# Four stacked sequence-mixing layers with gated projections and residual layer norms

A Trainium2 kernel in Tile, and a series of changes to it. Each change is traced through the code, then its result is given.

`Kernel` records a plan of weight units and callbacks for four layers over `T` = 256 tokens and `D` = 2048 features. Weights arrive by DMA in `raw` tiles and are split into a float32r high part and a remainder, and TensorE multiplies them with the transposed activations `xT` into PSUM, while side generators carry the attention and cell work between units. Where a layer ends in a layer norm, the last column group of its output projection is finished in the three parts of `PARTS`: `ln_part` adds the residual into `r`, and the statistics give the mean in `mv` and the reciprocal deviation in `lrstd`. `ln_pairs`, a generator advanced by `after_ln` and `chunked`, transposes `r` into the next layer's `xT` and spills `r` for the next residual. Accesses to each tile are tracked in code order, and the semaphores are derived from them.

## The inputs

The reference program's inputs, by name, type and shape:

~~~text
x: float32 [1, 256, 2048]
positions: int32 [1, 256]
mla_w_in: float32 [1, 2048, 3136]
mla_q_norm: float32 [1, 512]
mla_w_qb: float32 [1, 512, 3072]
mla_kv_norm: float32 [1, 512]
mla_w_kvb: float32 [1, 512, 4096]
mla_w_out: float32 [1, 2048, 2048]
ml_w_in: float32 [1, 2048, 8208]
ml_conv_w: float32 [1, 4, 2048]
ml_conv_b: float32 [1, 2048]
ml_gate_b: float32 [1, 16]
ml_head_norm: float32 [1, 2048]
ml_w_out: float32 [1, 2048, 2048]
ln_w: float32 [2, 2048]
ln_b: float32 [2, 2048]
a_norm_w_2: float32 [1, 2048]
a_w_in_2: float32 [1, 2048, 8192]
a_lb_logits_2: float32 [1, 2048]
a_out_norm_w_2: float32 [1, 2048]
a_w_out_2: float32 [1, 2048, 2048]
kv_norm_w_2: float32 [2048]
kv_w_2: float32 [2048, 4112]
kv_f_bias_2: float32 [16]
k_norm_w_2: float32 [128]
b_norm_w_2: float32 [1, 2048]
b_w_in_2: float32 [1, 2048, 4096]
b_q_norm_w_2: float32 [1, 128]
b_out_norm_w_2: float32 [1, 2048]
b_w_out_2: float32 [1, 2048, 2048]
~~~

## The kernel

This version passes the check below. Parts that the changes do not touch are left out, as marked.

~~~python
import math
from collections import deque
from contextlib import ExitStack
import numpy as np
import concourse.bass as bass
import concourse.tile as tile
from concourse import mybir
from concourse.masks import make_identity
F32 = mybir.dt.float32
F32R = mybir.dt.float32r
I32 = mybir.dt.int32
U32 = mybir.dt.uint32
AF = mybir.ActivationFunctionType
ALU = mybir.AluOpType
PSUM = bass.MemoryType.PSUM
D = 2048
T = 256
KT = D // 128
EPS = 1e-6
NEG = -1e30
ALPHA = 4.0 ** 0.25
HALF_BUFS = 6
WARM_UP = 3
RAW_BUFS = 4
HOLD = 3
XT_PIECES = 8
PARTS = ((0, 0, 512), (1, 0, 256), (1, 256, 256))
COLS = [
    ("mla_q_norm", 4), ("mla_kv_norm", 4), ("ml_conv_w", 64), ("ml_conv_b", 16),
    ("ml_head_norm", 16), ("a_norm_w_2", 16), ("a_lb_logits_2", 16), ("a_out_norm_w_2", 16),
    ("kv_norm_w_2", 16), ("b_norm_w_2", 16), ("b_out_norm_w_2", 16), ("k_norm_w_2", 1),
    ("b_q_norm_w_2", 1),
]
COL_AT = {}
_at = 0
for _n, _w in COLS:
    COL_AT[_n] = _at
    _at += _w
NCOLS = _at
def cut(start, widths):
    out = []
    for w in widths:
        out.append([(start, w)])
        start += w
    return out
def merged(t, h):
    v = t.rearrange("p s (a c b) -> p s a c b", c=2, b=h)[:, 0].copy()
    p, _, _, inner = [list(e) for e in v.ap]
    return bass.AP(tensor=v.tensor, offset=v.offset, ap=[p, [2 * h, 256 // h], [512 + h, 2], inner])
class Group:
    def __init__(self, kind, name, pieces, src, done, nk=2, k0=0, kts=16):
        self.kind, self.name, self.pieces, self.src, self.done = kind, name, pieces, src, done
        self.n = sum(w for _, w in pieces)
        self.nk, self.nd = nk, kts // nk
        self.k0 = k0
        self.psum = None
        self.part = None
# ... lines 58 to 80 left out
class Kernel:
    def __init__(self, nc, tc, d, layers=4):
        self.nc, self.tc, self.d = nc, tc, d
        self.layers = layers
        self.off = {}
        self.plan = []
        self.sides = deque()
        self.credit = 0.0
        self.cols = mla_groups()
    def unit(self, group, q):
        for dd in (2 * q, 2 * q + 1):
            self.plan.append(("unit", group, dd))
    def call(self, fn):
        self.plan.append(("call", fn))
    def whole(self, group):
        for q in range(group.nd // 2):
            self.unit(group, q)
    def load(self):
        u = self.n_loaded
        if u == len(self.units):
            return
        group, dd = self.units[u]
        name, nn = group.name, group.nk * group.n
        off = self.off.get(name, 0)
        self.off[name] = off + 128 * nn
        raw = self.raw_pool.tile([128, 1024], F32, name="raw", tag="raw")
        src = self.d[name][off : off + 128 * nn].rearrange("(p f) -> p f", p=128)
        if u < XT_PIECES:
            s = slice(u * 512, u * 512 + 512)
            self.nc.sync.dma_start(out=self.xraw[:, s], in_=self.d["xT"][:, s])
        for a, b in self.cuts(u, nn):
            self.nc.sync.dma_start(out=raw[:, a:b], in_=src[:, a:b])
        self.raws[u] = raw
        self.n_loaded += 1
    def cuts(self, u, n):
        return ((0, n // 2), (n // 2, n)) if u == 0 else ((0, n),)
    def split(self, u):
        group, dd = self.units[u]
        if u < XT_PIECES:
            self.split_xT(u)
        m = group.nk * group.n
        src = self.raws.pop(u)[:, :m]
        if group.part and group.nd - HOLD <= dd < group.nd - 1:
            hi, lo = (self.wt([128, 1024], n, HOLD - 1, F32R) for n in ("hold_hi", "hold_lo"))
        else:
            hi = self.hi_pool.tile([128, 1024], F32R, name="whi", tag="whi")
            lo = self.hi_pool.tile([128, 1024], F32R, name="wlo", tag="wlo")
# ... lines 128 to 134 left out
    def ensure_split(self, u):
        while self.n_split <= min(u, len(self.units) - 1):
            self.split(self.n_split)
            self.n_split += 1
    def matmuls(self, group, dd, hi, lo):
        nc = self.nc
        n, nk = group.n, group.nk
        if group.psum is None:
            if group.nk * group.n <= 128:
                group.psum = self.ps().unsqueeze(1)
            else:
                group.psum = self.acc_pool.tile([128, 2, 512], F32, name="acc", tag="acc")
# ... lines 147 to 151 left out
        def place(i):
            kk = dd * nk + i
            return group.k0 + kk, kk == 0, kk == last_kt
# ... lines 155 to 165 left out
        for i in range(nk):
            kt, first, last = place(i)
            for f in range((n + 127) // 128):
# ... lines 169 to 174 left out
                nc.tensor.matmul(out=o, lhsT=lw[:, i, c], rhs=xh[:, kt], start=False, stop=last,
                                 skip_group_check=True)
    def part_matmuls(self, o, group, dd, units, tt, at, w):
        nc = self.nc
        nk, n = group.nk, group.n
        xh, xl = group.src()
        t = slice(tt * 128, tt * 128 + 128)
        for q, (hi, lo) in enumerate(units):
            for i in range(nk):
# ... lines 184 to 189 left out
                nc.tensor.matmul(out=o, lhsT=xl[:, kt, t], rhs=h, start=False, stop=last)
    def part_unit(self, group, dd, cur):
        if group.psum is None:
            group.psum = [self.ps()[:, :w] for _, _, w in PARTS]
# ... lines 194 to 228 left out
    def side(self, gen, rate):
        self.sides.append([gen, rate])
    def step(self):
        try:
            next(self.sides[0][0])
        except StopIteration:
            self.sides.popleft()
    def tick(self):
        if not self.sides:
            self.credit = 0.0
            return
        self.credit += self.sides[0][1]
        while self.credit >= 1.0 and self.sides:
            self.step()
            self.credit -= 1.0
    def flush(self):
        while self.sides:
            self.step()
    def col(self, name, i=0, w=1):
        at = COL_AT[name] + i
        return self.colt[:, at : at + w]
    def ps(self):
        return self.ps_pool.tile([128, 512], F32, name="ps", tag="ps")
    def rstd(self, ss, n, w):
        nc = self.nc
        nc.vector.tensor_scalar(out=ss, in0=ss, scalar1=1.0 / n, scalar2=EPS, op0=ALU.mult, op1=ALU.add)
        nc.gpsimd.tensor_tensor(out=ss, in0=ss, in1=self.neghalf[:, :w], op=ALU.pow)
    def small(self, w, name):
        return self.sm_pool.tile([128, w], F32, name=name, tag=f"{name}{w}")
    def t_alloc(self):
        hi = self.t_pool.tile([128, KT, T], F32R, name="thi", tag="thi")
        lo = self.t_pool.tile([128, KT, T], F32R, name="tlo", tag="tlo")
        return hi, lo
    def evac_split(self, ps, dst, kt, w, cols=None):
        nc = self.nc
        hi, lo = dst
        if cols is None:
            oh = hi[:, kt : kt + w].rearrange("p a b -> p (a b)")
            ol = lo[:, kt : kt + w].rearrange("p a b -> p (a b)")
            nc.scalar.activation(out=oh, in_=ps, func=AF.Copy)
            nc.vector.tensor_tensor(out=ol, in0=ps, in1=oh.bitcast(F32), op=ALU.subtract)
            return
        for j in range(w):
            p = ps[:, j * 256 : j * 256 + 256]
            c = cols[:, j : j + 1]
            nc.scalar.activation(out=hi[:, kt + j], in_=p, func=AF.Copy, scale=c)
            nc.vector.scalar_tensor_tensor(
                out=lo[:, kt + j], in0=p, scalar=c, in1=hi[:, kt + j].bitcast(F32),
                op0=ALU.mult, op1=ALU.subtract,
            )
    def transpose(self, out, in_):
        self.nc.tensor.transpose(out, in_, self.ident)
    def transpose_pairs(self, src, w=2):
        p = self.ps()
        for j in range(w):
            for tt in range(2):
                self.transpose(p[:, j * 256 + tt * 128 : j * 256 + tt * 128 + 128],
                               src[:, tt, j * 128 : j * 128 + 128])
        return p[:, : w * 256]
    def to_T(self, src, dst, kt, cols=None):
        for b in range(2):
            p = self.transpose_pairs(src[:, :, b * 256 : b * 256 + 256])
            self.evac_split(p, dst, kt + 2 * b, 2, None if cols is None else cols[:, 2 * b : 2 * b + 2])
            yield
    def build(self):
        nc, tc = self.nc, self.tc
        with ExitStack() as es:
            def pool(name, bufs=1, **kw):
                return es.enter_context(tc.tile_pool(name=name, bufs=bufs, **kw))
# ... lines 298 to 308 left out
            self.spill = nc.dram_tensor("spill", (T, D), F32, kind="Internal").ap().rearrange(
# ... lines 310 to 320 left out
    def open_work(self, *names):
        self.close_work()
        self.work = ExitStack()
        self.w_pool = self.work.enter_context(self.tc.tile_pool(name="work", bufs=1))
    def close_work(self):
        if self.work is not None:
            self.work.close()
            self.work = None
    def wt(self, shape, name, bufs=1, dtype=F32, tag=None):
        return self.w_pool.tile(shape, dtype, name=name, tag=tag or name, bufs=bufs)
    def params(self):
        nc, c = self.nc, self.c_pool
        self.colt = c.tile([128, NCOLS], F32, name="cols")
        nc.gpsimd.dma_start(out=self.colt, in_=self.d["cols"])
        self.rowb = c.tile([128, 64], F32, name="rowb")
        nc.gpsimd.dma_start(out=self.rowb, in_=self.d["rows"].to_broadcast([128, 64]))
        self.pos = c.tile([128, 2], I32, name="pos")
        nc.gpsimd.dma_start(out=self.pos, in_=self.d["pos"])
        self.posf = c.tile([128, 2], F32, name="posf")
        self.cos2 = c.tile([128, 2, 64], F32, name="cos2")
        self.sin2 = c.tile([128, 2, 64], F32, name="sin2")
        self.inv = c.tile([128, 32], F32, name="inv_freq")
        nc.gpsimd.dma_start(out=self.inv, in_=self.d["inv_freq"].to_broadcast([128, 32]))
        self.fb = c.tile([16, 1], F32, name="fb")
        nc.gpsimd.dma_start(out=self.fb, in_=self.d["fb"])
        self.ident = c.tile([128, 128], F32, name="ident")
        make_identity(nc, self.ident)
        self.neghalf = c.tile([128, 8], F32, name="neghalf")
        nc.gpsimd.memset(self.neghalf, -0.5)
        self.tri = c.tile([128, 128], F32, name="tri")
# ... lines 351 to 353 left out
        self.one = c.tile([128, 1], F32, name="one")
        nc.gpsimd.memset(self.one, 1.0)
        self.identr = c.tile([16, 16], F32R, name="identr")
        self.rs = c.tile([128, 2], F32, name="rs")
        self.rs_sq = c.tile([128, 2], F32, name="rs_sq")
        self.rs_row = c.tile([128, 256], F32, name="rs_row")
        m = c.tile([128, 640], F32, name="masks")
# ... lines 361 to 369 left out
        self.mask_diag = c.tile([128, 128], U32, name="mask_diag")
# ... lines 371 to 373 left out
        for i in range(7):
            h = 1 << i
            nb = 64 // h
            mf = floats[:, 64 * i : 64 * i + 64]
            self.mask_f.append(mf)
            nc.gpsimd.memset(mf, 1.0)
            v = mf.rearrange("p (b j) -> p b j", b=nb)
            nc.gpsimd.affine_select(out=v, in_=v, pattern=[[-2 * h, nb], [0, h]], compare_op=ALU.is_ge,
                                    fill=0.0, base=0, channel_multiplier=1)
            nc.gpsimd.affine_select(out=v, in_=v, pattern=[[2 * h, nb], [0, h]], compare_op=ALU.is_ge,
                                    fill=0.0, base=h - 1, channel_multiplier=-1)
            m = c.tile([128, 64], U32, name=f"mask_h{h}")
            self.mask_h.append(m)
    def constants(self):
        nc = self.nc
        nc.vector.tensor_copy(out=self.identr, in_=self.ident[:16, :16])
        nc.vector.tensor_copy(out=self.mask_diag, in_=self.ident)
        for m, mf in zip(self.mask_h, self.mask_f):
            nc.vector.tensor_copy(out=m, in_=mf)
        self.rope_tables()
        for name, f in (("ml_head_norm", 0.25), ("a_out_norm_w_2", 0.5), ("b_out_norm_w_2", 0.5)):
            w = self.col(name, 0, 16)
            nc.vector.tensor_scalar(out=w, in0=w, scalar1=f, scalar2=None, op0=ALU.mult)
        w = self.col("b_q_norm_w_2")
        nc.vector.tensor_scalar(out=w, in0=w, scalar1=128.0 ** -0.5, scalar2=None, op0=ALU.mult)
    def rope_tables(self):
        nc, inv = self.nc, self.inv
        posf = self.posf
        nc.vector.tensor_copy(out=posf, in_=self.pos)
        ang = self.sin2[:, :, 0:32]
        n = self.sin2[:, :, 32:64]
        for tt in range(2):
            nc.vector.tensor_scalar(out=ang[:, tt], in0=inv, scalar1=posf[:, tt : tt + 1], scalar2=None,
                                    op0=ALU.mult)
        magic = 1.5 * 2.0 ** 23
        nc.vector.tensor_scalar(out=n, in0=ang, scalar1=1.0 / (2 * math.pi), scalar2=None, op0=ALU.mult)
        nc.vector.tensor_scalar(out=n, in0=n, scalar1=magic, scalar2=None, op0=ALU.add)
        nc.vector.tensor_scalar(out=n, in0=n, scalar1=-magic, scalar2=None, op0=ALU.add)
        rest = 2 * math.pi
        for bits in (5, 14, 23, 50):
            part = math.floor(rest * 2.0 ** bits) / 2.0 ** bits
            rest -= part
            nc.vector.scalar_tensor_tensor(out=ang, in0=n, scalar=-part, in1=ang, op0=ALU.mult, op1=ALU.add)
        nc.vector.tensor_scalar(out=ang, in0=ang, scalar1=math.pi * (1 - 1e-7), scalar2=-math.pi * (1 - 1e-7),
                                op0=ALU.min, op1=ALU.max)
        nc.scalar.activation(out=n, in_=ang, func=AF.Sin)
        c0 = self.cos2[:, :, 0:32]
        nc.scalar.activation(out=c0, in_=ang, func=AF.Sin, scale=0.5)
        nc.vector.tensor_tensor(out=c0, in0=c0, in1=c0, op=ALU.mult)
        nc.vector.tensor_scalar(out=c0, in0=c0, scalar1=-2.0, scalar2=1.0, op0=ALU.mult, op1=ALU.add)
        nc.vector.tensor_copy(out=self.cos2[:, :, 32:64], in_=c0)
        nc.vector.tensor_scalar(out=ang, in0=n, scalar1=-1.0, scalar2=None, op0=ALU.mult)
    def load_xT(self):
        self.xT = self.t_alloc()
        self.xraw = self.r_pool.tile([128, 2, D], F32, name="res", tag="res").rearrange("p a b -> p (a b)")
        for _ in range(RAW_BUFS):
            self.load()
        self.warm_up()
        self.params()
    def split_xT(self, c):
        src = self.xraw[:, c * 512 : c * 512 + 512]
        oh, ol = (t[:, 2 * c : 2 * c + 2].rearrange("p a b -> p (a b)") for t in self.xT)
        self.nc.scalar.activation(out=oh, in_=src, func=AF.Copy)
        self.nc.vector.tensor_tensor(out=ol, in0=src, in1=oh.bitcast(F32), op=ALU.subtract)
    def warm_up(self):
        nc = self.nc
        z = self.wt([128, 2, 512], "t4", 3)[:, 0]
        nc.gpsimd.memset(z, 0.0)
        p = self.ps()
        for _ in range(WARM_UP):
            nc.tensor.matmul(out=p, lhsT=z[:, 0:128], rhs=z, start=True, stop=True)
    def gate_silu(self, src, at, n):
        nc = self.nc
        for tt in range(2):
            g = self.G[:, tt, at : at + n]
            nc.scalar.activation(out=g, in_=src[:, tt], func=AF.Tanh, scale=0.5)
            nc.vector.scalar_tensor_tensor(out=g, in0=g, scalar=1.0, in1=src[:, tt], op0=ALU.add, op1=ALU.mult)
    def need(self, n):
        while self.g_done < n:
            self.step()
    def out_projection(self, name, done, begin, part=None):
        gs = [Group("x", name, self.cols["out"][c], lambda: self.gT, lambda ps, c=c: done(ps, c))
              for c in range(4)]
        for c in range(2):
            for dd in range(3):
                self.call(lambda dd=dd: self.need(dd + 1))
                self.unit(gs[c], dd)
        def late():
            self.need(4)
            self.flush()
            self.open_work()
            begin()
# ... lines 466 to 468 left out
        for c in range(2):
            self.unit(gs[c], 3)
        for c in range(2, 4):
            self.whole(gs[c])
    def xres(self, src, c):
        t = self.wt([128, 2, 512], "xres", 2)
        self.nc.gpsimd.dma_start(out=t, in_=src[:, :, c * 512 : c * 512 + 512])
        return t
    def ln_begin(self, layer, src):
        nc = self.nc
        self.r = self.r_pool.tile([128, 2, D], F32, name="res", tag="res")
        self.wrow = self.wt([128, D], "wrow")
        self.brow = self.wt([128, D], "brow")
        nc.gpsimd.dma_start(out=self.wrow, in_=self.d["ln_w"][layer : layer + 1, :].to_broadcast([128, D]))
        nc.gpsimd.dma_start(out=self.brow, in_=self.d["ln_b"][layer : layer + 1, :].to_broadcast([128, D]))
        self.stats = self.wt([128, 2, 8, 6], "stats")
        self.mv = self.wt([128, 2, 2], "mv")
        self.lrstd = self.wt([128, 2], "lrstd")
        self.xr = [self.xres(src, 0), self.xres(src, 1)]
        self.res_src = src
        self.ln_layer = layer
    def ln_done(self, ps, c):
        for tt in range(2):
            self.ln_sum(ps[:, tt], c, tt, 0, 512)
        if c < 2:
            self.xr.append(self.xres(self.res_src, c + 2))
    def ln_sum(self, ps, c, tt, at, w):
        nc = self.nc
        o = self.r[:, tt, c * 512 + at : c * 512 + at + w]
        nc.vector.scalar_tensor_tensor(out=o, in0=self.xr[c][:, tt, at : at + w], scalar=ALPHA,
                                       in1=ps, op0=ALU.mult, op1=ALU.add)
        for k in range(0, w, 256):
            nc.vector.bn_stats(out=self.stats[:, tt, 2 * c + (at + k) // 256], in_=o[:, k : k + 256])
    def ln_part(self, ps, tt, at, w):
        nc = self.nc
        self.ln_sum(ps, 3, tt, at, w)
        if at + w < 512:
            self.ln_centre(0, 0)
            self.ln_scale(0, 0)
            return
        r = self.lrstd[:, tt : tt + 1]
        nc.vector.bn_aggr(out=self.mv[:, tt], in_=self.stats[:, tt].rearrange("p a b -> p (a b)"))
        nc.vector.tensor_scalar(out=r, in0=self.mv[:, tt, 1:2], scalar1=EPS, scalar2=None, op0=ALU.add)
        nc.gpsimd.tensor_tensor(out=r, in0=r, in1=self.neghalf[:, :1], op=ALU.pow)
        if tt == 0:
            mr = self.small(2, "half")[:, :1]
            nc.vector.tensor_scalar(out=mr, in0=self.mv[:, 0, 0:1], scalar1=r, scalar2=-1.0, op0=ALU.mult,
                                    op1=ALU.mult)
            for c in range(1, 4):
                o = self.r[:, 0, c * 512 : c * 512 + 512]
                nc.scalar.activation(out=o, in_=o, func=AF.Identity, scale=r, bias=mr)
            return
        for t, k in ((1, 0), (0, 1), (1, 1)):
            self.ln_centre(t, k)
            self.ln_scale(t, k)
        for c in range(1, 4):
            self.ln_pool(self.wrow, ALU.mult, c)
            self.ln_pool(self.brow, ALU.add, c)
    def ln_pool(self, row, op, c):
        s = slice(c * 512, c * 512 + 512)
        o = self.r[:, 0, s]
        self.nc.gpsimd.tensor_tensor(out=o, in0=o, in1=row[:, s], op=op)
    def ln_centre(self, tt, k):
        s = slice(k * 256, k * 256 + 256)
        o = self.r[:, tt, s]
        self.nc.vector.scalar_tensor_tensor(out=o, in0=o, scalar=self.mv[:, tt, 0:1], in1=self.wrow[:, s],
                                            op0=ALU.subtract, op1=ALU.mult)
    def ln_scale(self, tt, k):
        s = slice(k * 256, k * 256 + 256)
        o = self.r[:, tt, s]
        self.nc.vector.scalar_tensor_tensor(out=o, in0=o, scalar=self.lrstd[:, tt : tt + 1], in1=self.brow[:, s],
                                            op0=ALU.mult, op1=ALU.add)
    def ln_squares(self, c, ss):
        sq = self.wt([128, 512], "sq", 1)
        for tt in range(2):
            self.nc.scalar.activation(out=sq, in_=self.r[:, tt, c * 512 : c * 512 + 512], func=AF.Square,
                                      accum_out=ss[:, tt, c : c + 1])
    def ln_pairs(self, layer, ss):
        for k in range(8):
            p = self.ps()
            for tt in range(2):
                self.transpose_half(p, k, tt)
            cols = self.col("a_norm_w_2", 2 * k, 2) if layer == 1 else None
            self.evac_split(p, self.xT, 2 * k, 2, cols)
            if 0 < k < 7:
                self.ln_centre(1, k + 1)
                self.ln_scale(1, k + 1)
            if k % 2 == 1:
                self.spill_chunk(k // 2)
            yield
        for c in range(4):
            if ss is not None:
                self.ln_squares(c, ss)
            if c % 2 == 1:
                yield
    def transpose_half(self, p, k, tt):
        for j in range(2):
            self.transpose(p[:, j * 256 + tt * 128 : j * 256 + tt * 128 + 128],
                           self.r[:, tt, k * 256 + j * 128 : k * 256 + j * 128 + 128])
    def rstd_row(self):
        nc = self.nc
        nc.vector.tensor_tensor(out=self.rs_sq, in0=self.rs, in1=self.rs, op=ALU.mult)
        p = self.ps()
        for tt in range(2):
            nc.tensor.matmul(out=p[:, tt * 128 : tt * 128 + 128], lhsT=self.rs[:, tt : tt + 1].to_broadcast([128, 128]),
                             rhs=self.ident, start=True, stop=True)
        nc.scalar.activation(out=self.rs_row, in_=p[:, :256], func=AF.Copy)
    def spill_chunk(self, c):
        s = slice(c * 512, c * 512 + 512)
        self.nc.gpsimd.dma_start(out=self.spill[:, :, s], in_=self.r[:, :, s])
    def drain(self, gen):
        for _ in gen:
            pass
    def out_only(self):
        for c in range(4):
            s = slice(c * 512, c * 512 + 512)
            self.nc.sync.dma_start(out=self.out[:, :, s], in_=self.r[:, :, s])
    def layer1(self):
        C = self.cols
        xT = lambda: self.xT
        cT = lambda: self.cT
        g = Group("x", "mla_w_in", C["cq"][0], xT, lambda ps: self.l1_latent(ps, 0, "mla_q_norm"))
        self.whole(g)
        self.call(self.constants)
        self.whole(Group("x", "mla_w_in", C["ckv"][0], xT, lambda ps: self.l1_latent(ps, 4, "mla_kv_norm")))
        at = 0
        for i, pieces in enumerate(C["z1"]):
            self.whole(Group("x", "mla_w_in", pieces, xT, lambda ps, i=i, at=at: self.l1_z(ps, i, at)))
            at += pieces[0][1] - (64 if i == 0 else 0)
        for i in range(2):
            self.whole(Group("x", "mla_w_qb", C["qr"][i], cT, lambda ps, i=i: self.l1_qrope(ps, i), kts=4))
# ... lines 600 to 605 left out
    def l1_begin(self):
        self.open_work()
        self.G = self.wt([128, 2, D], "G")
        self.load_xT()
    def l1_latents(self):
        R = self.r_pool.tile([128, 2, D], F32, name="res", tag="res").rearrange("p a b -> p (a b)")
# ... lines 612 to 621 left out
    def l1_latent(self, ps, k0, norm):
# ... lines 623 to 625 left out
        cn = self.wt([128, 2, 512], "t4", 3)
        ss = self.small(2, "ss")
        for tt in range(2):
            nc.scalar.activation(out=cn[:, tt], in_=ps[:, tt], func=AF.Square, accum_out=ss[:, tt : tt + 1])
        self.rstd(ss, 512, 2)
        for tt in range(2):
            nc.scalar.activation(out=cn[:, tt], in_=ps[:, tt], func=AF.Copy, scale=ss[:, tt : tt + 1])
        def gen():
            yield
            yield
            yield from self.to_T(cn, self.cT, k0, self.col(norm, 0, 4))
        self.side(gen(), 1)
    def rope(self, out, tmp, src, tt, nh):
# ... lines 639 to 647 left out
        nc.vector.tensor_tensor(out=t[:, :, 32:64], in0=s[:, :, 0:32], in1=sin, op=ALU.mult)
        nc.vector.tensor_tensor(out=out, in0=out, in1=tmp, op=ALU.add)
    def l1_z(self, ps, i, at):
        if i > 0:
# ... lines 652 to 658 left out
        def gen():
            yield
            p = self.ps()
            for ab in range(2):
                for tt in range(2):
                    self.transpose(p[:, ab * 256 + tt * 128 : ab * 256 + tt * 128 + 128],
                                   self.kp[:, tt, 64 - 64 * ab : 192 - 64 * ab])
            self.nc.scalar.activation(out=self.krT.rearrange("p a b -> p (a b)"), in_=p, func=AF.Copy)
            yield
        self.side(gen(), 1)
    def l1_qrope(self, ps, i):
# ... lines 670 to 673 left out
        def gen():
            yield
            yield
            for k in range(2):
                p = self.transpose_pairs(a[:, :, k * 256 : k * 256 + 256])
                self.nc.scalar.activation(
                    out=self.qrT[:, 4 * i + 2 * k : 4 * i + 2 * k + 2].rearrange("p a b -> p (a b)"),
                    in_=p, func=AF.Copy)
                yield
        self.side(gen(), 1)
    def l1_qk(self, ps, name, i):
        while self.scored < i:
            self.step()
        t = self.wt([128, 4, 256], name) if name == "qT" else self.kT1
        flat = ps.rearrange("p a b -> p (a b)")
        o = t.rearrange("p a b -> p (a b)")
        if name == "qT":
            self.nc.scalar.activation(out=o, in_=flat, func=AF.Copy)
        else:
            self.nc.vector.tensor_copy(out=o, in_=flat)
        setattr(self, name, t)
    def l1_v(self, ps, i):
        v = self.wt([128, 2, 512], "V", 2)
        self.nc.scalar.activation(out=v.rearrange("p a b -> p (a b)"), in_=ps.rearrange("p a b -> p (a b)"),
                                  func=AF.Copy)
        self.side(self.l1_attention(i, self.qT, self.kT, v), 3.5)
    def softmax(self, S, mask, scale, fac):
        nc = self.nc
        P = self.wt([128, 384], "P", 4)
        mn, rs = self.small(2, "mn"), self.small(2, "rs")
        for tt, (s, m) in enumerate(((S[0], mask[:, 128:256]), (S[1], mask))):
            p = P[:, 0:128] if tt == 0 else P[:, 128:384]
            nc.vector.tensor_tensor_reduce(out=p, in0=s, in1=m, scale=-scale, scalar=3e38, op0=ALU.add,
                                           op1=ALU.min, accum_out=mn[:, tt : tt + 1])
        for tt in range(2):
            p = P[:, 0:128] if tt == 0 else P[:, 128:384]
            nc.scalar.activation(out=p, in_=p, func=AF.Exp, scale=-1.0, bias=mn[:, tt : tt + 1],
                                 accum_out=rs[:, tt : tt + 1])
        if fac != 1.0:
# ... lines 713 to 715 left out
    def p_transposed(self, P, eng):
        p = self.ps()
        PT = self.wt([128, 384], "PT", 4)
        for k in range(3):
            self.transpose(p[:, k * 128 : k * 128 + 128], P[:, k * 128 : k * 128 + 128])
        if eng == 0:
            self.nc.scalar.activation(out=PT, in_=p[:, :384], func=AF.Copy)
        else:
            self.nc.vector.tensor_copy(out=PT, in_=p[:, :384])
        return PT
    def pv(self, PT, V, j):
        nc = self.nc
        c = slice(j * 128, j * 128 + 128)
        o = self.ps()[:, :256].rearrange("p (a b) -> p a b", b=128)
        nc.tensor.matmul(out=o[:, 0], lhsT=PT[:, 0:128], rhs=V[:, 0, c], start=True, stop=True)
        nc.tensor.matmul(out=o[:, 1], lhsT=PT[:, 128:256], rhs=V[:, 0, c], start=True, stop=False)
        nc.tensor.matmul(out=o[:, 1], lhsT=PT[:, 256:384], rhs=V[:, 1, c], start=False, stop=True)
        return o
    def l1_attention(self, i, qT, kT, V):
# ... lines 735 to 740 left out
        for j in range(4):
            h = 4 * i + j
            p = self.ps()
            S = (p[:, 0:128], p[:, 128:384])
            for tt in range(2):
                t = slice(tt * 128, tt * 128 + 128)
                ks = slice(0, 128 + 128 * tt)
                nc.tensor.matmul(out=S[tt], lhsT=qT[:, j, t], rhs=kT[:, j, ks], start=True, stop=False)
                nc.tensor.matmul(out=S[tt], lhsT=self.qrT[:, h // 2, t], rhs=self.krT[:, h % 2, ks],
                                 start=False, stop=True)
            Ps.append(self.softmax(S, self.mask_chunk, 192.0 ** -0.5, 0.5))
            yield
        self.scored += 1
        yield
        yield
        for j in range(4):
            PTs.append(self.p_transposed(Ps[j][0], j % 2))
            yield
        for j in range(4):
            o = self.pv(PTs[j], V, j)
            for tt in range(2):
                at = (4 * i + j) * 128
                nc.vector.scalar_tensor_tensor(
                    out=gn[:, tt, j * 128 : j * 128 + 128], in0=o[:, tt], scalar=Ps[j][1][:, tt : tt + 1],
                    in1=self.G[:, tt, at : at + 128], op0=ALU.mult, op1=ALU.mult)
            yield
        yield
        yield from self.to_T(gn, self.gT, 4 * i)
        self.g_done += 1
    def after_ln(self, layer):
        self.xT = self.t_alloc()
        ss = None
        if layer == 1:
            ss = self.sum_sq = self.wt([128, 2, 4], "sum_sq")
        self.boundary = self.ln_pairs(layer, ss)
        next(self.boundary)
        next(self.boundary)
        if self.layers == layer + 1:
            self.drain(self.boundary)
            self.out_only()
    def stream_rstd(self):
        self.nc.vector.tensor_reduce(out=self.rs, in_=self.sum_sq, axis=mybir.AxisListType.X, op=ALU.add)
        self.rstd(self.rs, D, 2)
        yield
        yield
        self.rstd_row()
        yield
    def chunked(self, group):
        for dd in range(group.nd):
            self.plan.append(("unit", group, dd))
            self.call(lambda: next(self.boundary))
    def layer2(self):
        C = self.cols
        xT = lambda: self.xT
        at = 0
        for i, pieces in enumerate(C["z2"]):
            g = Group("x", "ml_w_in", pieces, xT, lambda ps, i=i, at=at: self.l2_z(ps, i, at))
            (self.chunked if i == 0 else self.whole)(g)
            at += pieces[0][1] - (16 if i == 0 else 0)
        for i in range(4):
            self.whole(Group("x", "ml_w_in", C["o2"][i], xT, lambda ps, i=i: self.l2_o(ps, i)))
        for i in range(4):
            self.whole(Group("w", "ml_w_in", C["qk2"][i], xT, lambda ps, i=i: self.l2_qk(ps, i)))
            self.whole(Group("x", "ml_w_in", C["v2"][i], xT, lambda ps, i=i: self.l2_v(ps, i)))
        self.out_projection("ml_w_out", self.ln_done, lambda: self.ln_begin(1, self.spill),
                            (self.ln_part, lambda ps: self.after_ln(1)))
    def l2_begin(self):
        self.open_work()
        self.G = self.wt([128, 2, D], "G")
        self.gT = None
        self.g_done = 0
    def l2_z(self, ps, i, at):
        if i > 0:
            self.gate_silu(ps[:, :, :408], at, 408)
            return
        self.l2_begin()
        nc = self.nc
        gts = self.wt([128, 2, 16], "gts")
        for tt in range(2):
            nc.vector.tensor_tensor(out=gts[:, tt], in0=ps[:, tt, 0:16], in1=self.rowb[:, 0:16], op=ALU.add)
        self.gate_silu(ps[:, :, 16:432], at, 416)
        self.side(self.l2_gates(gts), 1)
    def ln_table(self):
        self.nc.scalar.preload_act_table_set("natural_log_exp_and_others")
    def log_sigmoid(self, f, tmp):
        nc = self.nc
        self.ln_table()
        nc.scalar.activation(out=tmp, in_=f, func=AF.Abs)
        nc.scalar.activation(out=tmp, in_=tmp, func=AF.Exp, scale=-1.0)
        nc.scalar.activation(out=tmp, in_=tmp, func=AF.Ln, bias=1.0)
        nc.vector.scalar_tensor_tensor(out=tmp, in0=f, scalar=0.0, in1=tmp, op0=ALU.min, op1=ALU.subtract)
    def cumsum(self, lf, w):
        nc = self.nc
        o = self.ps()[:, : 2 * w].rearrange("p (a b) -> p a b", b=w)
        nc.tensor.matmul(out=o[:, 0], lhsT=self.tri, rhs=lf[:, 0], start=True, stop=True)
        nc.tensor.matmul(out=o[:, 1], lhsT=self.one.to_broadcast([128, 128]), rhs=lf[:, 0], start=True, stop=False)
        nc.tensor.matmul(out=o[:, 1], lhsT=self.tri, rhs=lf[:, 1], start=False, stop=True)
        return o
    def l2_gates(self, gts):
# ... lines 840 to 846 left out
        F = self.cumsum(lf, 8)
        self.a = self.wt([128, 2, 8], "a")
        nc.vector.tensor_tensor(out=self.a, in0=gts[:, :, 0:8], in1=F, op=ALU.subtract)
        nc.vector.tensor_copy(out=lf, in_=F)
        yield
# ... lines 852 to 854 left out
        M = self.wt([8, 256], "M")
# ... lines 856 to 859 left out
        self.Mlo = self.wt([8, 256], "Mlo", dtype=F32R)
        nc.scalar.activation(out=self.Mhi, in_=M, func=AF.Copy)
        nc.vector.tensor_tensor(out=self.Mlo, in0=M, in1=self.Mhi.bitcast(F32), op=ALU.subtract)
        yield
        p = self.ps()
        for tt in range(2):
            nc.tensor.transpose(p[:, tt * 8 : tt * 8 + 8], M[:, tt * 128 : tt * 128 + 128], self.ident[:8, :8])
        self.expm = self.wt([128, 2, 8], "expm")
        nc.vector.tensor_tensor(out=self.expm, in0=p[:, :16].rearrange("p (a b) -> p a b", b=8), in1=lf, op=ALU.add)
        nc.scalar.activation(out=self.expm, in_=self.expm, func=AF.Exp, scale=-1.0)
        yield
    def l2_o(self, ps, i):
        nc = self.nc
        for tt in range(2):
            th = self.wt([128, 512], "t2", 2)
            g = self.G[:, tt, i * 512 : i * 512 + 512]
            nc.scalar.activation(out=th, in_=ps[:, tt], func=AF.Tanh, scale=0.5)
            nc.vector.scalar_tensor_tensor(out=g, in0=th, scalar=1.0, in1=g, op0=ALU.add, op1=ALU.mult)
    def l2_qk(self, ps, i):
        nc = self.nc
        xin = self.wt([128, 4, 259], "xin")
        acc = self.wt([128, 4, 256], "qk", 2)
        nc.gpsimd.memset(xin[:, :, 0:3], 0.0)
        nc.scalar.activation(out=xin[:, :, 3:259], in_=ps.rearrange("p a (b c) -> p (a b) c", c=256), func=AF.Copy)
        for f in range(4):
            tl = (8 if f >= 2 else 0) + 2 * i + f % 2
# ... lines 886 to 896 left out
    def l2_v(self, ps, i):
        nc = self.nc
        V = self.wt([128, 2, 2, 257], "V", 2)
        nc.gpsimd.memset(V[:, :, :, 256:257], 1.0)
        for tt in range(2):
            nc.scalar.activation(out=V[:, tt, :, 0:256], in_=ps[:, tt].rearrange("p (a b) -> p a b", b=256),
                                 func=AF.Copy)
        self.side(self.l2_cell(i, self.qk, V), 1)
    def l2_cell(self, i, qk, V):
# ... lines 906 to 911 left out
        for j in range(2):
# ... lines 913 to 921 left out
            W = self.wt([128, 384], "W", 2)
# ... lines 923 to 927 left out
            PT = self.wt([128, 384], "PT", 2)
# ... lines 929 to 932 left out
        for j in range(2):
            h = 2 * i + j
            PT = PTs[j]
# ... lines 936 to 961 left out
    def layer3(self):
        C = self.cols
# ... lines 964 to 975 left out
    def l3_begin(self):
# ... lines 977 to 983 left out
        self.QK = self.r_pool.tile([128, 2, D], F32, name="res", tag="res").rearrange(
# ... lines 985 to 988 left out
    def gate_silu_rs(self, ps, at, n):
        nc = self.nc
        half = self.small(2, "half")
        nc.vector.tensor_scalar(out=half, in0=self.rs, scalar1=0.5, scalar2=None, op0=ALU.mult)
        for tt in range(2):
            g = self.G[:, tt, at : at + n]
            nc.scalar.activation(out=g, in_=ps[:, tt], func=AF.Tanh, scale=half[:, tt : tt + 1])
            nc.vector.scalar_tensor_tensor(out=g, in0=g, scalar=1.0, in1=ps[:, tt], op0=ALU.add, op1=ALU.mult)
    def l3_gate(self, ps, i):
        if i > 0:
            self.gate_silu_rs(ps, i * 512, 512)
            return
        def gen():
            yield
            yield
            yield from self.stream_rstd()
            self.l3_begin()
            self.gate_silu_rs(ps, 0, 512)
            yield
        self.side(gen(), 1)
# ... lines 1009 to 1027 left out
    def l3_v(self, ps, i):
        v = self.V[i] = self.wt([128, 2, 512], "V", 2)
        for tt in range(2):
            self.nc.scalar.activation(out=v[:, tt], in_=ps[:, tt], func=AF.Copy, scale=self.rs[:, tt : tt + 1])
    def l3_fq(self, ps, pair):
        nc = self.nc
        QK = self.QK[:, pair % 3].rearrange("p (a b) -> p a b", b=512)
# ... lines 1035 to 1048 left out
    def l3_heads(self, pair, QK, ls, ks):
# ... lines 1050 to 1052 left out
        A = self.A[pair % 2]
        PS = self.QK[:, 3].rearrange("p (a b) -> p a b", b=512)
        S, P = PS[:, 0], PS[:, 1]
# ... lines 1056 to 1072 left out
        E = [self.l3_level(0, QK, PS)]
# ... lines 1074 to 1123 left out
    def l3_values(self, pair, A, Ax):
        nc = self.nc
        V = self.V[pair // 2]
# ... lines 1127 to 1154 left out
    def l3_level(self, i, QK, PS):
        nc = self.nc
        h = 1 << i
        E = self.wt([128, 512], "E", 3)
# ... lines 1159 to 1168 left out
    def l3_out_begin(self):
        self.r = self.r_pool.tile([128, 2, D], F32, name="res", tag="res")
        self.xr = [self.xres(self.spill, 0), self.xres(self.spill, 1)]
        self.sum_sq = self.wt([128, 2, 4], "sum_sq")
        self.xT = self.t_alloc()
# ... lines 1174 to 1184 left out
        def gen():
            yield
            yield from self.to_T(self.r[:, :, s], self.xT, 4 * c, self.col("b_norm_w_2", 4 * c, 4))
            for tt in range(2):
                nc.scalar.activation(out=sq, in_=self.r[:, tt, s], func=AF.Square,
                                     accum_out=self.sum_sq[:, tt, c : c + 1])
            yield
        self.side(gen(), 1)
    def layer4(self):
        C = self.cols
# ... lines 1195 to 1227 left out
    def l4_qk(self, ps, i, which):
        nc = self.nc
        if which == "q" and i == 0:
            self.flush()
            self.qT = self.r_pool.tile([128, 2, D], F32, name="res", tag="res").rearrange(
# ... lines 1233 to 1252 left out
        def gen():
            yield
            yield
            yield
            for b in range(2):
                p = self.transpose_pairs(n[:, :, b * 256 : b * 256 + 256])
                nc.scalar.activation(out=dst[:, 2 * b : 2 * b + 2].rearrange("p a b -> p (a b)"), in_=p,
                                     func=AF.Copy, scale=w)
                yield
# ... lines 1262 to 1275 left out
    def l4_v(self, ps, i):
        v = self.wt([128, 2, 512], "V", 1)
        for tt in range(2):
            self.nc.scalar.activation(out=v[:, tt], in_=ps[:, tt], func=AF.Copy, scale=self.rs[:, tt : tt + 1])
        self.side(self.l4_attention(i, self.kT, v), 2 if i == 3 else 1.6)
# ... lines 1281 to 1324 left out
    def l4_out_begin(self):
        self.xr = [self.xres(self.spill, 0), self.xres(self.spill, 1)]
    def l4_sum(self, ps, c, tt, at, w):
        x = self.xr[c][:, tt, at : at + w]
        self.nc.vector.tensor_tensor(out=x, in0=x, in1=ps, op=ALU.add)
        self.nc.sync.dma_start(out=self.out[:, tt, c * 512 + at : c * 512 + at + w], in_=x)
    def l4_done(self, ps, c):
        for tt in range(2):
            self.l4_sum(ps[:, tt], c, tt, 0, 512)
        if c < 2:
            self.xr.append(self.xres(self.spill, c + 2))
WEIGHTS = ["mla_w_in", "mla_w_qb", "mla_w_kvb", "mla_w_out", "ml_w_in", "ml_w_out", "a_w_in_2", "a_w_out_2",
           "kv_w_2", "b_w_in_2", "b_w_out_2"]
def pack(w, plan, name):
    w = np.asarray(w)
    w = w.reshape(w.shape[-2], w.shape[-1])
# ... lines 1341 to 1349 left out
    return np.concatenate(parts)
def host_arrays(plan, inp):
    arrays = {}
    names = {e[1].name for e in plan if e[0] == "unit"}
# ... lines 1354 to 1377 left out
def build_program(nc, inp, layers=4):
    probe = Kernel(nc, None, None, layers)
    probe.layer1()
    for k in range(2, layers + 1):
        getattr(probe, f"layer{k}")()
    arrays = host_arrays(probe.plan, inp)
    d = {n: nc.dram_tensor(f"in_{n}_dram", a.shape, mybir.dt.from_np(a.dtype), kind="ExternalInput").ap()
         for n, a in arrays.items()}
    d["out"] = nc.dram_tensor("out_0_dram", (1, T, D), F32, kind="ExternalOutput").ap()
    with tile.TileContext(nc) as tc:
        Kernel(nc, tc, d, layers).build()
    return {f"in_{n}_dram": a for n, a in arrays.items()}
def kernel(**inputs):
    import concourse.bacc as _bacc
    from concourse.bass_utils import run_bass_kernel_spmd as _run
    nc = _bacc.Bacc("TRN2", target_bir_lowering=False, num_devices=1)
    arrays = build_program(nc, inputs)
    r = _run(nc, [arrays], core_ids=[0])
    return r.results[0]["out_0_dram"]
~~~

## The check

Each version is built for the chip and then run in the instruction-level simulator with its race detector on. The run must end, and the outputs must be finite and agree with the reference within bounds. A version can fail by a data race (a PSUM bank conflict among them), a semaphore race, a deadlock, NaN or inf, wrong values, a read of memory that it has not written, or a refusal by the build. The simulator fills memory that was never written with NaN and refuses most reads of bytes that still belong to an earlier tile. Tile gives a tile its slot at its first write; tiles of one tag take their slots in the order in which the code first writes them, while other ready work may be reordered; a deadlock over slots is found when the kernel is built.

## Change 1, to the kernel above

~~~diff
--- before.py
+++ after.py
@@ -29,7 +29,7 @@
     ("mla_q_norm", 4), ("mla_kv_norm", 4), ("ml_conv_w", 64), ("ml_conv_b", 16),
     ("ml_head_norm", 16), ("a_norm_w_2", 16), ("a_lb_logits_2", 16), ("a_out_norm_w_2", 16),
     ("kv_norm_w_2", 16), ("b_norm_w_2", 16), ("b_out_norm_w_2", 16), ("k_norm_w_2", 1),
-    ("b_q_norm_w_2", 1),
+    ("b_q_norm_w_2", 1), ("ln_w", 32), ("ln_b", 32),
 ]
 COL_AT = {}
 _at = 0
@@ -394,6 +394,9 @@
         for name, f in (("ml_head_norm", 0.25), ("a_out_norm_w_2", 0.5), ("b_out_norm_w_2", 0.5)):
             w = self.col(name, 0, 16)
             nc.vector.tensor_scalar(out=w, in0=w, scalar1=f, scalar2=None, op0=ALU.mult)
+        for name in ("ln_w", "ln_b"):
+            w = self.col(name, 16, 16)
+            nc.vector.tensor_tensor(out=w, in0=w, in1=self.col("a_norm_w_2", 0, 16), op=ALU.mult)
         w = self.col("b_q_norm_w_2")
         nc.vector.tensor_scalar(out=w, in0=w, scalar1=128.0 ** -0.5, scalar2=None, op0=ALU.mult)
     def rope_tables(self):
@@ -500,61 +503,66 @@
         for k in range(0, w, 256):
             nc.vector.bn_stats(out=self.stats[:, tt, 2 * c + (at + k) // 256], in_=o[:, k : k + 256])
     def ln_part(self, ps, tt, at, w):
-        nc = self.nc
         self.ln_sum(ps, 3, tt, at, w)
-        if at + w < 512:
-            self.ln_centre(0, 0)
-            self.ln_scale(0, 0)
-            return
+        if at + w == 512:
+            self.ln_stats(tt)
+            if tt == 0:
+                for c in range(2):
+                    self.ln_hat(c, 0)
+    def ln_stats(self, tt):
+        nc = self.nc
         r = self.lrstd[:, tt : tt + 1]
         nc.vector.bn_aggr(out=self.mv[:, tt], in_=self.stats[:, tt].rearrange("p a b -> p (a b)"))
         nc.vector.tensor_scalar(out=r, in0=self.mv[:, tt, 1:2], scalar1=EPS, scalar2=None, op0=ALU.add)
         nc.gpsimd.tensor_tensor(out=r, in0=r, in1=self.neghalf[:, :1], op=ALU.pow)
-        if tt == 0:
-            mr = self.small(2, "half")[:, :1]
-            nc.vector.tensor_scalar(out=mr, in0=self.mv[:, 0, 0:1], scalar1=r, scalar2=-1.0, op0=ALU.mult,
-                                    op1=ALU.mult)
-            for c in range(1, 4):
-                o = self.r[:, 0, c * 512 : c * 512 + 512]
-                nc.scalar.activation(out=o, in_=o, func=AF.Identity, scale=r, bias=mr)
-            return
-        for t, k in ((1, 0), (0, 1), (1, 1)):
-            self.ln_centre(t, k)
-            self.ln_scale(t, k)
-        for c in range(1, 4):
-            self.ln_pool(self.wrow, ALU.mult, c)
-            self.ln_pool(self.brow, ALU.add, c)
-    def ln_pool(self, row, op, c):
+    def ln_hat(self, c, *tts):
+        for tt in tts:
+            o = self.r[:, tt, c * 512 : c * 512 + 512]
+            self.nc.vector.tensor_scalar(out=o, in0=o, scalar1=self.mv[:, tt, 0:1],
+                                         scalar2=self.lrstd[:, tt : tt + 1], op0=ALU.subtract, op1=ALU.mult)
+    def ln_affine(self, c):
+        nc = self.nc
         s = slice(c * 512, c * 512 + 512)
-        o = self.r[:, 0, s]
-        self.nc.gpsimd.tensor_tensor(out=o, in0=o, in1=row[:, s], op=op)
-    def ln_centre(self, tt, k):
-        s = slice(k * 256, k * 256 + 256)
-        o = self.r[:, tt, s]
-        self.nc.vector.scalar_tensor_tensor(out=o, in0=o, scalar=self.mv[:, tt, 0:1], in1=self.wrow[:, s],
-                                            op0=ALU.subtract, op1=ALU.mult)
-    def ln_scale(self, tt, k):
-        s = slice(k * 256, k * 256 + 256)
-        o = self.r[:, tt, s]
-        self.nc.vector.scalar_tensor_tensor(out=o, in0=o, scalar=self.lrstd[:, tt : tt + 1], in1=self.brow[:, s],
-                                            op0=ALU.mult, op1=ALU.add)
+        for tt in range(2):
+            o = self.r[:, tt, s]
+            nc.gpsimd.tensor_tensor(out=o, in0=o, in1=self.wrow[:, s], op=ALU.mult)
+            nc.gpsimd.tensor_tensor(out=o, in0=o, in1=self.brow[:, s], op=ALU.add)
+        self.spill_chunk(c)
     def ln_squares(self, c, ss):
         sq = self.wt([128, 512], "sq", 1)
         for tt in range(2):
             self.nc.scalar.activation(out=sq, in_=self.r[:, tt, c * 512 : c * 512 + 512], func=AF.Square,
                                       accum_out=ss[:, tt, c : c + 1])
-    def ln_pairs(self, layer, ss):
-        for k in range(8):
-            p = self.ps()
-            for tt in range(2):
-                self.transpose_half(p, k, tt)
-            cols = self.col("a_norm_w_2", 2 * k, 2) if layer == 1 else None
-            self.evac_split(p, self.xT, 2 * k, 2, cols)
-            if 0 < k < 7:
-                self.ln_centre(1, k + 1)
-                self.ln_scale(1, k + 1)
-            if k % 2 == 1:
-                self.spill_chunk(k // 2)
+    def ln_chunks(self, layer, ss):
+        nc = self.nc
+        ahead = [self.ps() for _ in range(3)]
+        for k, p in enumerate(ahead):
+            self.transpose_half(p, k, 0)
+        for c in range(2):
+            self.ln_hat(c, 1)
+        for c in range(4):
+            for b in range(2):
+                kt = 4 * c + 2 * b
+                k = kt // 2
+                if k < 3:
+                    p = ahead[k]
+                else:
+                    p = self.ps()
+                    self.transpose_half(p, k, 0)
+                self.transpose_half(p, k, 1)
+                if b == 0 and c < 2:
+                    self.ln_hat(c + 2, 0, 1)
+                t = self.wt([128, 512], "lnt", 2)
+                w, bias = (self.col(n, 16 * layer + kt, 2) for n in ("ln_w", "ln_b"))
+                nc.scalar.activation(out=t[:, 0:256], in_=p[:, 0:256], func=AF.Identity, scale=w[:, 0:1],
+                                     bias=bias[:, 0:1])
+                nc.vector.tensor_scalar(out=t[:, 256:512], in0=p[:, 256:512], scalar1=w[:, 1:2],
+                                        scalar2=bias[:, 1:2], op0=ALU.mult, op1=ALU.add)
+                hi = self.xT[0][:, kt : kt + 2].rearrange("p a b -> p (a b)")
+                lo = self.xT[1][:, kt : kt + 2].rearrange("p a b -> p (a b)")
+                nc.scalar.activation(out=hi, in_=t, func=AF.Copy)
+                nc.vector.tensor_tensor(out=lo, in0=t, in1=hi.bitcast(F32), op=ALU.subtract)
+            self.ln_affine(c)
             yield
         for c in range(4):
             if ss is not None:
@@ -772,7 +780,7 @@
         ss = None
         if layer == 1:
             ss = self.sum_sq = self.wt([128, 2, 4], "sum_sq")
-        self.boundary = self.ln_pairs(layer, ss)
+        self.boundary = self.ln_chunks(layer, ss)
         next(self.boundary)
         next(self.boundary)
         if self.layers == layer + 1:
@@ -786,8 +794,8 @@
         self.rstd_row()
         yield
     def chunked(self, group):
-        for dd in range(group.nd):
-            self.plan.append(("unit", group, dd))
+        for q in range(4):
+            self.unit(group, q)
             self.call(lambda: next(self.boundary))
     def layer2(self):
         C = self.cols
~~~

The layer norm now normalises `r` in place, transposes it, applies `ln_w`/`ln_b` per column while filling `xT`, and leaves the row affine and spill to `ln_affine`. Two things are to be checked: whether both `transpose_half` reads of each chunk of `r` fall after its `ln_hat` and before its `ln_affine`, and whether `chunked`'s four `next(self.boundary)` calls write each `xT` chunk before its units read it.

`PARTS` gives `ln_part` half 0 whole and half 1 in two parts. The part with `tt` 0 ends at 512, so `ln_stats(0)` and then `ln_hat` on chunks 0 and 1 of `r[:, 0]` run there. In `ln_chunks` the three `ahead` transposes read `r[:, 0, 0:768]`, inside those chunks, and `self.ln_hat(c, 1)` precedes the first `self.transpose_half(p, k, 1)`. Trips 0 and 1 call `self.ln_hat(c + 2, 0, 1)`, ahead of k = 4 to 7. `self.ln_affine(c)` closes trip c, after k = 2c and 2c + 1 are transposed for both halves. Tracked accesses to `r` keep this order.

The generator yields four times in the chunk loop and twice in the squares loop, six in all; `after_ln` takes two and `chunked` four. Trip c fills kt 4c to 4c + 3, so kt 0 to 7 are written before `chunked` starts. Its pair q reads kt 4q to 4q + 3. The call after q = 0 fills 8 to 11 and the one after q = 1 fills 12 to 15, so pairs 2 and 3 find their chunks written.

Verdict: it passes the check.

Result: the version passed the check.

## Change 2, on top of change 1

~~~diff
--- before.py
+++ after.py
@@ -394,9 +394,6 @@
         for name, f in (("ml_head_norm", 0.25), ("a_out_norm_w_2", 0.5), ("b_out_norm_w_2", 0.5)):
             w = self.col(name, 0, 16)
             nc.vector.tensor_scalar(out=w, in0=w, scalar1=f, scalar2=None, op0=ALU.mult)
-        for name in ("ln_w", "ln_b"):
-            w = self.col(name, 16, 16)
-            nc.vector.tensor_tensor(out=w, in0=w, in1=self.col("a_norm_w_2", 0, 16), op=ALU.mult)
         w = self.col("b_q_norm_w_2")
         nc.vector.tensor_scalar(out=w, in0=w, scalar1=128.0 ** -0.5, scalar2=None, op0=ALU.mult)
     def rope_tables(self):
~~~

The change removes from `constants` the loop that multiplies columns 16 to 31 of `ln_w` and `ln_b` by `a_norm_w_2`. Two things are to be checked: whether the `xT` that `ln_chunks` writes for layer 1 still carries the factor `a_norm_w_2` that layer 3's projections need, and whether `r`, `spill` and `sum_sq` take their affine from `wrow` and `brow` alone.

`ln_chunks` forms `t` from the transposed normalised rows as a product with `ln_w` columns plus `ln_b` columns, both taken at `16 * layer + kt`. For `layer` 1 these are columns 16 to 31, the very columns that the removed loop multiplied by `a_norm_w_2` in the version it starts from. With the loop gone, `t` is the plain affine, and `hi` and `lo` of `xT` are formed from it. The row factor `self.rs` holds one value per token and is applied after the projection, as in `gate_silu_rs` and `l3_v`. A weight per input feature cannot be recovered there, because the projection has already summed over the 2048 features. The factor is lost.

`ln_affine` multiplies `r` by `self.wrow` and adds `self.brow`, which `ln_begin` loads from the separate `ln_w` and `ln_b` arrays. `spill_chunk` stores that `r`, and `ln_squares` sums its squares into `sum_sq`. The residual and the row factor therefore stay right, and the fault sits in `xT` alone: layer 3 projects features that lack their norm weight, so the final output is wrong.

Verdict: it gives wrong values.

Result: the version gave wrong values.

~~~text
output 0 (1, 256, 2048): relative error 3.492e-01 (under 2e-2 is asked for); farthest at (0, 184, 373): -32.98719024658203 for 24.321025848388672
~~~

## Change 3, to the kernel above

~~~diff
--- before.py
+++ after.py
@@ -29,7 +29,7 @@
     ("mla_q_norm", 4), ("mla_kv_norm", 4), ("ml_conv_w", 64), ("ml_conv_b", 16),
     ("ml_head_norm", 16), ("a_norm_w_2", 16), ("a_lb_logits_2", 16), ("a_out_norm_w_2", 16),
     ("kv_norm_w_2", 16), ("b_norm_w_2", 16), ("b_out_norm_w_2", 16), ("k_norm_w_2", 1),
-    ("b_q_norm_w_2", 1),
+    ("b_q_norm_w_2", 1), ("ln_w", 32), ("ln_b", 32),
 ]
 COL_AT = {}
 _at = 0
@@ -394,6 +394,9 @@
         for name, f in (("ml_head_norm", 0.25), ("a_out_norm_w_2", 0.5), ("b_out_norm_w_2", 0.5)):
             w = self.col(name, 0, 16)
             nc.vector.tensor_scalar(out=w, in0=w, scalar1=f, scalar2=None, op0=ALU.mult)
+        for name in ("ln_w", "ln_b"):
+            w = self.col(name, 16, 16)
+            nc.vector.tensor_tensor(out=w, in0=w, in1=self.col("a_norm_w_2", 0, 16), op=ALU.mult)
         w = self.col("b_q_norm_w_2")
         nc.vector.tensor_scalar(out=w, in0=w, scalar1=128.0 ** -0.5, scalar2=None, op0=ALU.mult)
     def rope_tables(self):
@@ -503,56 +506,61 @@
         nc = self.nc
         self.ln_sum(ps, 3, tt, at, w)
         if at + w < 512:
-            self.ln_centre(0, 0)
-            self.ln_scale(0, 0)
             return
         r = self.lrstd[:, tt : tt + 1]
         nc.vector.bn_aggr(out=self.mv[:, tt], in_=self.stats[:, tt].rearrange("p a b -> p (a b)"))
         nc.vector.tensor_scalar(out=r, in0=self.mv[:, tt, 1:2], scalar1=EPS, scalar2=None, op0=ALU.add)
         nc.gpsimd.tensor_tensor(out=r, in0=r, in1=self.neghalf[:, :1], op=ALU.pow)
+        self.ln_centre(tt, 0)
         if tt == 0:
             mr = self.small(2, "half")[:, :1]
+            self.ln_scale(tt, 0)
             nc.vector.tensor_scalar(out=mr, in0=self.mv[:, 0, 0:1], scalar1=r, scalar2=-1.0, op0=ALU.mult,
                                     op1=ALU.mult)
             for c in range(1, 4):
                 o = self.r[:, 0, c * 512 : c * 512 + 512]
                 nc.scalar.activation(out=o, in_=o, func=AF.Identity, scale=r, bias=mr)
-            return
-        for t, k in ((1, 0), (0, 1), (1, 1)):
-            self.ln_centre(t, k)
-            self.ln_scale(t, k)
-        for c in range(1, 4):
-            self.ln_pool(self.wrow, ALU.mult, c)
-            self.ln_pool(self.brow, ALU.add, c)
+            self.ln_pool(self.wrow, ALU.mult, 1)
+        else:
+            self.ln_scale(tt, 0)
+            self.ln_pool(self.brow, ALU.add, 1)
+            for c in range(2, 4):
+                self.ln_pool(self.wrow, ALU.mult, c)
+                self.ln_pool(self.brow, ALU.add, c)
     def ln_pool(self, row, op, c):
         s = slice(c * 512, c * 512 + 512)
         o = self.r[:, 0, s]
         self.nc.gpsimd.tensor_tensor(out=o, in0=o, in1=row[:, s], op=op)
-    def ln_centre(self, tt, k):
-        s = slice(k * 256, k * 256 + 256)
+    def ln_centre(self, tt, c):
+        s = slice(c * 512, c * 512 + 512)
         o = self.r[:, tt, s]
         self.nc.vector.scalar_tensor_tensor(out=o, in0=o, scalar=self.mv[:, tt, 0:1], in1=self.wrow[:, s],
                                             op0=ALU.subtract, op1=ALU.mult)
-    def ln_scale(self, tt, k):
-        s = slice(k * 256, k * 256 + 256)
-        o = self.r[:, tt, s]
-        self.nc.vector.scalar_tensor_tensor(out=o, in0=o, scalar=self.lrstd[:, tt : tt + 1], in1=self.brow[:, s],
-                                            op0=ALU.mult, op1=ALU.add)
+    def ln_scale(self, tt, c):
+        for a in (c * 512, c * 512 + 256):
+            o = self.r[:, tt, a : a + 256]
+            self.nc.vector.scalar_tensor_tensor(out=o, in0=o, scalar=self.lrstd[:, tt : tt + 1],
+                                                in1=self.brow[:, a : a + 256], op0=ALU.mult, op1=ALU.add)
     def ln_squares(self, c, ss):
         sq = self.wt([128, 512], "sq", 1)
         for tt in range(2):
             self.nc.scalar.activation(out=sq, in_=self.r[:, tt, c * 512 : c * 512 + 512], func=AF.Square,
                                       accum_out=ss[:, tt, c : c + 1])
-    def ln_pairs(self, layer, ss):
+    def ln_pairs(self, ss):
+        ahead = [self.ps() for _ in range(2)]
+        for k, p in enumerate(ahead):
+            self.transpose_half(p, k, 0)
         for k in range(8):
-            p = self.ps()
-            for tt in range(2):
-                self.transpose_half(p, k, tt)
-            cols = self.col("a_norm_w_2", 2 * k, 2) if layer == 1 else None
-            self.evac_split(p, self.xT, 2 * k, 2, cols)
-            if 0 < k < 7:
-                self.ln_centre(1, k + 1)
-                self.ln_scale(1, k + 1)
+            if k < 2:
+                p = ahead[k]
+            else:
+                p = self.ps()
+                self.transpose_half(p, k, 0)
+            self.transpose_half(p, k, 1)
+            self.evac_split(p, self.xT, 2 * k, 2)
+            if k % 2 == 0 and k < 6:
+                self.ln_centre(1, k // 2 + 1)
+                self.ln_scale(1, k // 2 + 1)
             if k % 2 == 1:
                 self.spill_chunk(k // 2)
             yield
@@ -772,7 +780,7 @@
         ss = None
         if layer == 1:
             ss = self.sum_sq = self.wt([128, 2, 4], "sum_sq")
-        self.boundary = self.ln_pairs(layer, ss)
+        self.boundary = self.ln_pairs(ss)
         next(self.boundary)
         next(self.boundary)
         if self.layers == layer + 1:
~~~

The change adds `ln_w`/`ln_b` columns scaled by `a_norm_w_2`, widens centring and scaling to 512 columns, transposes two half-pairs ahead, and calls `evac_split` without `cols`. Two things are to be checked: whether every chunk of `r` is centred, scaled and shifted exactly once before `transpose_half` reads it, and whether the `xT` that `ln_pairs` writes after layer 2 carries `a_norm_w_2`.

With `tt` 0, `ln_part` centres and scales columns 0 to 511 of `r[:, 0]`, applies `Identity` with `scale=r, bias=mr` to chunks 1 to 3, and multiplies chunk 1 by `wrow`. The part ending at 256 returns. The last part treats `r[:, 1, 0:512]`, adds `brow` to chunk 1 of half 0, and runs both pool steps on chunks 2 and 3. `ln_pairs` treats chunks 1, 2 and 3 of half 1 at k = 0, 2 and 4, ahead of their transposes, which start at k = 2, 4 and 6. The lookahead reads only `r[:, 0, 0:512]`. Every chunk gets each step once.

`self.evac_split(p, self.xT, 2 * k, 2)` leaves `cols` at `None`, and that branch copies `ps` into `hi` and the remainder into `lo` with no factor. The loop in `constants` scales columns of `colt`, but `ln_centre`, `ln_scale` and `ln_pool` take `wrow` and `brow`, loaded from other arrays. After layer 2 `xT` is the layer norm without `a_norm_w_2`. `self.rs` scales whole tokens after the projection, so layer 3 computes wrong values.

Verdict: it gives wrong values.

Result: the version gave wrong values.

~~~text
output 0 (1, 256, 2048): relative error 3.492e-01 (under 2e-2 is asked for); farthest at (0, 184, 373): -32.986324310302734 for 24.321025848388672
~~~
